# A change to a kernel

A Trainium2 kernel in raw Bass. Each change is traced through the code before it is run; then its result is given, and at the end why.

## The inputs

From the reference program:

~~~python
D_MODEL = 1024
BATCH = 1
SEQ = 256
DEPTH = 2
N_MIXERS = 2
N_A_LAYERS = (DEPTH + 1) // 2
N_B_LAYERS = DEPTH // 2
ATT_HEADS = 16
ATT_KV_HEADS = 4
HEAD_DIM = D_MODEL // ATT_HEADS
GROUP = ATT_HEADS // ATT_KV_HEADS
IDX_HEADS = 8
IDX_DIM = 64
TOPK_MAX = 256
Q_BLOCK = 128
ROPE_THETA = 10000.0
Q_COLS = ATT_HEADS * HEAD_DIM
KV_COLS = ATT_KV_HEADS * HEAD_DIM
IQ_COLS = IDX_HEADS * IDX_DIM
IK_COLS = IDX_DIM
IW_COLS = IDX_HEADS
IN_COLS = Q_COLS + 2 * KV_COLS + IQ_COLS + IK_COLS + IW_COLS
RWKV_HEAD = 64
RWKV_HEADS = D_MODEL // RWKV_HEAD
DECAY_LORA = 64
ICL_LORA = 64
GATE_LORA = 160
LNX_EPS = 64e-5
D_FF = 4 * D_MODEL
NORM_EPS = 1e-6
N_MIXERS_2 = 4
CONV_WIDTH = 3
CONV_DIM = D_MODEL
DIL_WINDOWS = (128, 512, 2048)
DIL_RATES = (1, 4, 16)
DIL_HEADS = 8
DIL_HEAD_DIM = D_MODEL // DIL_HEADS
DIL_DIM = DIL_HEADS * DIL_HEAD_DIM
SWA_HALF = 128
SWA_Q_HEADS = 16
SWA_KV_HEADS = 4
SWA_HEAD_DIM = 64
SWA_DIM = SWA_Q_HEADS * SWA_HEAD_DIM
DIFF_HEADS = 8
def setup_inputs(seed=0):
    out = dict(first_inputs(seed))
    for name, value in second_inputs(seed + 1).items():
        if name != "x":
            out[name + "_2"] = value
    return out
def setup_inputs(seed=0):
    import zlib
    import numpy as np
    out = dict(_drawn_inputs(seed))
    spreads = {}
    factors = {'rwkv_w1': 8.0,
     'rwkv_w2': 8.0,
     'rwkv_a0': 3.184,
     'rwkv_a1': 3.501,
     'rwkv_a2': 3.645,
     'rwkv_k_k': 4.519,
     'rwkv_k_a': 4.311,
     'rwkv_r_k': 3.441,
     'rwkv_lnx_w': 7.426,
     'rwkv_lnx_b': 7.47,
     'norm_g_2': 5.55,
     'final_g_2': 2.829}
    for name, (base, spread) in spreads.items():
        noise = np.random.default_rng([zlib.crc32(name.encode()), seed]).standard_normal(out[name].shape)
        drawn = base * np.exp(spread * noise) if base else spread * noise
        out[name] = __import__('jax').numpy.asarray(drawn.astype(out[name].dtype))
    for name, factor in factors.items():
        out[name] = (out[name] * factor).astype(out[name].dtype)
    return out
~~~

## The kernel

This version passes the check below. Parts that the changes do not touch are left out, as marked.

~~~python
from contextlib import ExitStack
import numpy as np
import concourse.bass as bass
from concourse import mybir
F32 = mybir.dt.float32
F32R = mybir.dt.float32r
BF16 = mybir.dt.bfloat16
ACT = mybir.ActivationFunctionType
ALU = mybir.AluOpType
AX = mybir.AxisListType
P = 128
SEQ = 256
TILES = SEQ // P
D = 1024
KT = D // P
# ... lines 16 to 20 left out
BLOCK = 512
PER_BLOCK = 4
# ... lines 23 to 40 left out
FF_STEPS = FF // BLOCK
# ... lines 42 to 51 left out
STREAM = {}
# ... lines 53 to 55 left out
    STREAM[_name] = _at
# ... lines 57 to 63 left out
def shape_constants():
    p = np.arange(P)
    t = np.arange(SEQ)
    ident = np.eye(P, dtype=np.float32)
# ... lines 68 to 103 left out
def program(nc, A, out):
    parts, _, parts_bf = shape_constants()
    with ExitStack() as keep:
        def sem(name):
            return keep.enter_context(nc.semaphore(name))
        def room(stack):
            return lambda name, shape, dt=F32: stack.enter_context(nc.sbuf_tensor(name, shape, dt))
        sb = room(keep)
        bank = [keep.enter_context(nc.psum_tensor(f"bank{b}", [P, BLOCK], F32)) for b in range(8)]
# ... lines 113 to 124 left out
        w_hi = sb("w_hi", [P, RING, GRAN], F32R)
        w_lo = sb("w_lo", [P, RING, GRAN], F32R)
        X = sb("X", [P, TILES, D])
        n_const = sum(int(np.prod(v.shape[1:])) for v in parts.values())
        n_const_bf = sum(int(np.prod(v.shape[1:])) for v in parts_bf.values())
        const = sb("const", [P, n_const])
        const_bf = sb("const_bf", [P, n_const_bf], BF16)
        gate = sb("gate", [P, 2, D])
        scale_row = sb("scale_row", [P, D])
        pcol = sb("pcol", [P, PARAM_COLS])
        mod_col = sb("mod_col", [P, 2, 2 * KT])
        gain = sb("gain", [P, 2, KT])
# ... lines 137 to 142 stand in the diff
        view, at = {}, 0
        for name, v in parts.items():
            n = int(np.prod(v.shape[1:]))
            view[name] = const[:, at:at + n]
            at += n
        at = 0
# ... lines 149 to 152 left out
        ident, ident_bf, ones, unit = view["ident"], view["ident_bf"], view["ones"], view["unit"]
# ... lines 154 to 163 left out
        xn = scope(xn_plan)
# ... lines 165 to 175 left out
        act_f = sb("act_f", [P, KT, SEQ])
        act_hi, act_lo = [], []
# ... lines 178 to 228 left out
        S = scope(dsa_plan)
# ... lines 230 to 235 left out
        def column(first, n=KT):
            return pcol[:, first:first + n]
        MIXER = [column(KT * l) for l in range(2)]
        MLPN = [column(16 + KT * l) for l in range(2)]
# ... lines 240 to 246 left out
        hi_ready, lo_ready, granule_used = sem("hi_ready"), sem("lo_ready"), sem("granule_used")
# ... lines 248 to 250 left out
        half_ready = sem("half_ready")
        cond_ready = sem("cond_ready")
        squared, rstd_ready, rstd_step = sem("squared"), sem("rstd_ready"), sem("rstd_step")
        xn_ready, turned, f_ready = sem("xn_ready"), sem("turned"), sem("f_ready")
        act_hi_ready, act_lo_ready = sem("act_hi_ready"), sem("act_lo_ready")
        x_updated, x_step = sem("x_updated"), sem("x_step")
# ... lines 257 to 288 left out
        DVE_STEPS = ("own", "turned", "cross", "grow0", "square_t", "keys", "reads", "grow1", "fourth_t", "grow2", "grow3",
                     "grow3_t", "grow4", "grow4_t", "grow5", "u", "w", "carry", "flow", "gain")
        ACT_STEPS = ("tok", "square", "fourth", "eighth", "kept", "half", "taken", "whole", "u", "w", "y")
        def at_pe(it, name):
            return it * len(PE_STEPS) + PE_STEPS.index(name) + 1
        def at_dve(it, name):
# ... lines 295 to 301 stand in the diff
        def turned_units(u):
            return u + max(0, u - KV_HEADS)
        turned_before = turned_units(TILES * KV_HEADS)
        def number(base, k, it, turn=8):
            return base + k if it is None else it * turn + (base + k)
        @block.sync
        def _(sp):
            def load(base, k, src, it=None, turn=8):
                g, slot = number(base, k, it, turn), (base + k) % RING
                if it is not None or g >= RING:
# ... lines 312 to 315 left out
                sp.dma_start(dst, src).then_inc(loaded[slot], 16)
# ... lines 317 to 362 left out
            def store():
                for i in range(TILES):
                    sp.wait_ge(out_ready, i + 1)
                    sp.dma_start(out[0, i * P:(i + 1) * P, :], xn[:, i, :]).then_inc(stored, 16)
                sp.wait_ge(stored, 16 * TILES)
            for i in range(TILES):
                sp.dma_start(X[:, i, :], A["x"][0, i * P:(i + 1) * P, :]).then_inc(x_loaded, 16)
# ... lines 370 to 372 left out
            load_mlp(1)
            load_conv()
            load_dil()
# ... lines 376 to 388 stand in the diff
            def modulation(l):
                w = A["w_mod_2"][l].rearrange("(k p) (n c) -> n k p c", p=P, c=D)
                done = KT * l
                def load(n, k):
                    pool.dma_start(M["mod_w"][:, n, :], w[n, k]).then_inc(mod_loaded[n], 16)
                def take(n, k):
# ... lines 395 to 398 left out
                    else:
                        pool.tensor_tensor(total, total, part, ALU.add).then_inc(mod_used[n], 1)
# ... lines 401 to 412 left out
            def load_lora():
                pool.wait_ge(x_updated, 8)
# ... lines 415 to 421 left out
            def load_g2():
                pool.wait_ge(granule_used, STREAM["rwkv_out"])
# ... lines 424 to 426 left out
            def centre_values(half):
                at = slice(4 * half, 4 * half + 4)
                for h, rows in enumerate((slice(RN, P), slice(0, RN))):
                    v = R["uv"][rows, at, :, h, :].rearrange("p a c n -> p (a c) n")
                    mean = R["v_mean"][rows, at, :].rearrange("p a c -> p (a c)").unsqueeze(2).broadcast_to([RN, 4 * CHUNKS, RN])
                    pool.tensor_tensor(v, v, mean, ALU.add).then_inc(v_centred, 1)
# ... lines 433 to 447 left out
                pool.tensor_tensor(R["kk"][:, at, :], R["kk"][:, at, :], R["sg"][:, at, :], ALU.mult)
# ... lines 449 to 455 left out
            def rwkv():
# ... lines 457 to 462 left out
                pool.tensor_tensor(mixer["a"][:, at, :], mixer["a"][:, at, :], R["kk"][:, at, :], ALU.mult).then_inc(b_late, 1)
# ... lines 464 to 497 left out
                                       mixer["a"][:, :, c * CHUNK:(c + 1) * CHUNK], ALU.mult).then_inc(y_gained, 1)
            def conv_edges():
                pool.wait_ge(x_updated, 16)
# ... lines 501 to 515 stand in the diff
            rstd(5)
            rstd(6)
            rstd(7)
        @block.scalar
        def _(act):
            def split_hi(base, k, it=None, turn=8):
                g, slot = number(base, k, it, turn), (base + k) % RING
                lap = (base + k) // RING + 1
                act.wait_ge(loaded[slot], 16 * lap if it is None else it * (16 * turn // RING) + 16 * lap)
                if it is not None or g >= RING:
                    act.wait_ge(granule_used, g - RING + 1)
                act.activation(w_hi[:, slot, :], raw[:, slot, :], ACT.Copy).then_inc(hi_ready, 1)
            def split_block(base, k0, it=None, turn=8):
                for q in range(PER_BLOCK):
                    split_hi(base, k0 + q, it, turn)
# ... lines 531 to 535 left out
            def square(i, sem_, count):
                act.wait_ge(sem_, count)
                act.activation(xn[:, i, :], X[:, i, :], ACT.Square, accum_out=stat[:, i:i + 1]).then_inc(squared, 1)
# ... lines 539 to 546 stand in the diff
                for b in range(4):
                    act.wait_ge(turned, 4 * n + b + 1)
                    act.activation(act_hi[0][:, 2 * b:2 * b + 2, :].rearrange("p k t -> p (k t)"), bank[4 + b][:, :], ACT.Copy).then_inc(act_hi_ready, 1)
            def rope_move(r, k, src, xs, rot, n, half):
# ... lines 551 to 553 left out
                act.activation(xs[:, slot, 0:n], src, ACT.Copy)
                for first in range(0, P, half):
                    to = first + half if (first // half) % 2 == 0 else first - half
                    mv = act.activation(rot[to:to + half, slot, 0:n], src[first:first + half, :], ACT.Copy)
# ... lines 558 to 570 left out
            def dsa():
# ... lines 572 to 582 left out
                act.wait_ge(granule_used, base + 4)
# ... lines 584 to 592 left out
                act.wait_ge(granule_used, base + 8)
# ... lines 594 to 608 left out
                act.wait_ge(granule_used, base + 12)
                rope_bank(4, 0)
                rope_bank(5, 1)
                act.wait_ge(granule_used, base + 16)
# ... lines 613 to 632 left out
                for u in range(units):
# ... lines 634 to 638 left out
                    if u < PER_BLOCK:
                        split_hi(STREAM["dsa_out"], u)
                round_turned(1)
                split_block(STREAM["dsa_out"], 4)
            def mlp(l):
                base, done = STREAM[f"mlp{l}"], 2 * FF_STEPS * l
# ... lines 645 to 653 stand in the diff
                        act.activation(M["relu"][:, b, :], bank[first_bank + b][:, :], ACT.Relu).then_inc(up_relu, 1)
                def round_mid(it, slot):
                    for b in range(2):
# ... lines 657 to 681 left out
                last = FF_STEPS - 1
# ... lines 683 to 688 left out
            def rwkv_in():
                base = STREAM["rkv"]
                def round_mix(c):
                    for b in range(4):
                        act.wait_ge(mixed, 4 * c + b + 1)
                        act.activation(act_hi[c % 2][:, 2 * b:2 * b + 2, :], act_f[:, 2 * b:2 * b + 2, :], ACT.Copy).then_inc(mix_hi, 1)
                def leave(n):
                    act.wait_ge(granule_used, base + PER_BLOCK * (n + 1))
                    c, half = n // 2, n % 2
                    for j in range(2):
                        src = bank[2 * half + j][:, :]
                        if c < 2:
                            at = 4 * half + 2 * j
                            dst, src = R["rr" if c == 0 else "k"][:, at:at + 2, :], src.rearrange("p (k t) -> p k t", k=2)
                            act.activation(dst, src, ACT.Copy).then_inc(rkv_copied, 1)
# ... lines 704 to 729 left out
                act.activation(R["pinv"][:, :, :], R["kk"][:, :, :], ACT.Square).then_inc(kk_squared, 1)
# ... lines 731 to 736 left out
            def rwkv_mid():
                root(1)
                for pair in range(PAIRS):
                    act.wait_ge(lora2_full, 2 * (pair // 2) + 2)
                    src = slice(pair % 2 * SEQ, (pair % 2 + 1) * SEQ)
# ... lines 742 to 818 left out
            def rwkv_out():
# ... lines 820 to 827 left out
                def round_out(b):
                    act.wait_ge(mixed, 24 + b + 1)
                    act.activation(act_hi[0][:, 2 * b:2 * b + 2, :], act_f[:, 2 * b:2 * b + 2, :], ACT.Copy).then_inc(mix_hi, 1)
# ... lines 831 to 842 left out
            def conv():
# ... lines 844 to 847 left out
                act.wait_ge(x_updated, 18)
# ... lines 849 to 854 left out
                for half in range(2):
                    at = 16 * half
                    split_block(base, at + 4)
                    act.wait_ge(granule_used, base + at + 4)
# ... lines 859 to 869 left out
                    act.wait_ge(granule_used, base + at + 16)
# ... lines 871 to 874 left out
                    for j in range(2):
                        act.wait_ge(conv_y, 2 * half + j + 1)
                        dst = slice(4 * half + 2 * j, 4 * half + 2 * j + 2)
                        act.activation(act_hi[1][:, dst, :], two(C["y"], j), ACT.Copy).then_inc(act_hi_ready, 1)
                split_block(STREAM["conv_out"], 4)
            def dilated():
# ... lines 881 to 884 left out
                with act.Fori(0, 6) as it:
                    for n in range(2):
                        split_block(base, 4 * n + 4, it)
                        act.wait_ge(granule_used, it * 8 + (base + 4 * (n + 1)))
                        for j in range(2):
                            rope_move(it * 4 + (8 + 2 * n + j), 2 * n + j, bank[2 * n + j][:, :], L["xs"], L["rot"], BLOCK, DIL_HD // 2)
                for n in range(4):
# ... lines 892 to 895 left out
                    act.wait_ge(granule_used, base + PER_BLOCK * (13 + n))
# ... lines 897 to 900 left out
                def exps(u):
                    slot, first = u % 2, 2 * (u % 3)
# ... lines 903 to 937 left out
        def _(dve):
            def split_lo(base, k, it=None, turn=8):
                g, slot = number(base, k, it, turn), (base + k) % RING
                dve.wait_ge(hi_ready, g + 1)
                dve.tensor_tensor(w_lo[:, slot, :], raw[:, slot, :], w_hi[:, slot, :].bitcast(F32), ALU.subtract).then_inc(lo_ready, 1)
            def split_block(base, k0, it=None, turn=8):
                for q in range(PER_BLOCK):
                    split_lo(base, k0 + q, it, turn)
            def normalise(n):
                for i in range(TILES):
                    dve.wait_ge(rstd_ready, TILES * n + i + 1)
                    dve.tensor_scalar(xn[:, i, :], X[:, i, :], stat[:, 4 + i:5 + i], None, ALU.mult).then_inc(xn_ready, 1)
            def scale_turned(n, b, dst, g, ready, shift=None, banks=(4, 5, 6, 7)):
                dve.wait_ge(turned, 4 * n + b + 1)
                for kk in range(2):
                    kt = 2 * b + kk
                    src = bank[banks[b]][:, kk * SEQ:(kk + 1) * SEQ]
                    if shift is None:
                        st = dve.tensor_scalar(dst[:, kt, :], src, g[:, kt:kt + 1], None, ALU.mult)
# ... lines 957 to 970 stand in the diff
                    at = (slice(None), slice(2 * b, 2 * b + 2), slice(None))
                    dve.tensor_tensor(act_lo[0][at], bank[4 + b][:, :].rearrange("p (k t) -> p k t", k=2),
                                      act_hi[0][at].bitcast(F32), ALU.subtract).then_inc(act_lo_ready, 1)
            def rope_sum(r, k, dst, xs, rot, table, n):
# ... lines 975 to 983 left out
                dve.tensor_tensor(dst, dst, grp(rot), ALU.add).then_inc(rope_done, 1)
            def add_out(name, n, l=None, tmp=None):
                dve.wait_ge(granule_used, STREAM[name] + PER_BLOCK * (n + 1))
                for i in range(TILES):
                    at = slice(n * BLOCK, (n + 1) * BLOCK)
                    to, src = X[:, i, at], bank[2 * n + i][:, :]
                    if l is not None:
                        step = 4 * l + 2 * n + i
                        if n:
                            dve.wait_ge(x_updated, (18 if l == 0 else 22) + i + 1)
                        dve.tensor_tensor(tmp[:, i, :], src, gate[:, l, at], ALU.mult).then_inc(x_step, 1)
                        dve.wait_ge(x_step, step + 1)
                        src = tmp[:, i, :]
                    dve.tensor_tensor(to, to, src, ALU.add).then_inc(x_updated, 1)
# ... lines 998 to 1004 stand in the diff
                    split_lo(STREAM[following], PER_BLOCK - 1)
            def dsa():
                base = STREAM["dsa"]
                def rope(r, dst, n=BLOCK):
                    rope_sum(r, r, dst, S["xs"], S["rot"], rope64, n)
                normalise(0)
                dve.wait_ge(params_loaded, 16)
                scale_and_split(0, 0, MIXER[0], lag=4)
                split_block(base, 0)
                dve.wait_ge(const_loaded, 32)
                dve.tensor_scalar(less_k_a[:, :], K_A, -1.0, 1.0, ALU.mult, ALU.add).then_inc(less_ready, 1)
# ... lines 1016 to 1023 left out
                for m in range(TILES * IDX_HEADS):
# ... lines 1025 to 1030 left out
                    dve.scalar_tensor_tensor(score[i], relu, S["wi"][:, i, h:h + 1], score[i] if h else causal[:, i, 0:seen(i)],
                                             ALU.mult, ALU.add).then_inc(scored, 1)
# ... lines 1033 to 1046 left out
                for i in range(TILES):
# ... lines 1048 to 1050 left out
                    dve.tensor_tensor(S["bias"][:, i, 0:seen(i)], score[i], causal[:, i, 0:seen(i)], ALU.add).then_inc(selected, 1)
# ... lines 1052 to 1082 left out
                for u in range(units):
# ... lines 1084 to 1090 left out
                    if u < PER_BLOCK:
                        split_lo(STREAM["dsa_out"], u)
                output(units - 1)
                rest_turned(1)
                split_block(STREAM["dsa_out"], 4)
# ... lines 1096 to 1103 stand in the diff
                    for b in range(2):
                        dve.wait_ge(up_relu, it * 2 + (done + b + 1))
                        dve.tensor_tensor(M["sq"][:, b, :], M["relu"][:, b, :], M["relu"][:, b, :], ALU.mult).then_inc(up_sq, 1)
                def rest_mid(it, slot):
                    for b in range(2):
                        at = (slice(None), slot, slice(2 * b, 2 * b + 2), slice(None))
                        dve.wait_ge(mid_hi, it * 2 + (done + b + 1))
                        dve.tensor_tensor(M["lo"][at], M["sq"][:, b, :].rearrange("p (k t) -> p k t", k=2),
                                          M["hi"][at].bitcast(F32), ALU.subtract).then_inc(mid_lo, 1)
                def step(it):
# ... lines 1114 to 1121 left out
                    for q in range(1, PER_BLOCK):
                        split_lo(base, 8 + q, it)
# ... lines 1124 to 1126 left out
                last = FF_STEPS - 1
                square(last)
                split_lo(base, 4 + 8 * last)
                rest_mid(last, 1)
                for q in range(1, PER_BLOCK):
                    split_lo(base, 4 + 8 * last + q)
# ... lines 1133 to 1142 stand in the diff
                dve.wait_ge(mod_full, 3 * l + 1)
                dve.tensor_tensor(mod_col[:, l, :], bank[7][:, 0:2 * KT], B_MOD[l], ALU.add).then_inc(mod_ready, 1)
                dve.wait_ge(mod_ready, 4 * l + 1)
                dve.scalar_tensor_tensor(gain[:, l, :], mod_col[:, l, KT:2 * KT], 1.0, NORM2[l], ALU.add, ALU.mult).then_inc(mod_ready, 1)
                dve.wait_ge(gate_loaded, 32)
                for n, b in enumerate((6, 0)):
                    dve.wait_ge(mod_full, 3 * l + 2 + n)
                    to = gate[:, l, n * BLOCK:(n + 1) * BLOCK]
                    dve.tensor_tensor(to, to, bank[b][:, :], ALU.add).then_inc(mod_ready, 1)
            def rwkv_in():
# ... lines 1153 to 1162 left out
                def rest_part(c, b):
                    dve.wait_ge(mix_hi, 4 * c + b + 1)
                    at = (slice(None), slice(2 * b, 2 * b + 2), slice(None))
                    dve.tensor_tensor(act_lo[c % 2][at], act_f[at], act_hi[c % 2][at].bitcast(F32), ALU.subtract).then_inc(mix_lo, 1)
# ... lines 1167 to 1172 left out
                for b in range(4):
# ... lines 1174 to 1178 left out
                    dve.tensor_tensor(xx[:, at, :], hT[:, at, 0:SEQ], hT[:, at, 1:SEQ + 1], ALU.subtract).then_inc(shifted, 1)
# ... lines 1180 to 1200 left out
                dve.tensor_tensor(R["kk"][:, :, :], R["k"][:, :, :], K_K.unsqueeze(2).broadcast_to([P, PAIRS, SEQ]), ALU.mult).then_inc(kk_made, 1)
                for half in range(2):
                    dve.wait_ge(rkv_copied, 10 + 2 * half)
                    at = slice(4 * half, 4 * half + 4)
                    for h, rows in enumerate((slice(RN, P), slice(0, RN))):
                        dve.tensor_reduce(R["v_mean"][rows, at, :].rearrange("p a c -> p (a c)"),
                                          R["uv"][rows, at, :, h, :].rearrange("p a c n -> p (a c) n"), AX.X, ALU.add).then_inc(v_step, 1)
# ... lines 1208 to 1213 left out
            def rwkv_mid():
# ... lines 1215 to 1218 left out
                for half in range(2):
# ... lines 1220 to 1225 left out
                    dve.tensor_tensor(sg[:, at, :], cum[:, at, :], sg[:, at, :], ALU.subtract).then_inc(cum_less, 1)
                for b in range(4):
# ... lines 1228 to 1230 left out
                    dve.tensor_tensor(R["kk"][:, at, :], R["kk"][:, at, :], bank[b][:, :].rearrange("p (k t) -> p k t", k=2), ALU.mult).then_inc(kk_ready, 1)
# ... lines 1232 to 1235 left out
                dve.tensor_tensor(mixer["a"][:, at, :], mixer["a"][:, at, :], R["kk"][:, at, :], ALU.mult).then_inc(b_ready, 1)
            def scan_loop():
# ... lines 1238 to 1250 left out
                    dve.tensor_tensor(R["kk"][:, at, :], R["kk"][:, at, :], R["sg"][:, at, :], ALU.mult)
# ... lines 1252 to 1256 left out
                for it in range(SCAN_TURNS):
# ... lines 1258 to 1261 left out
                    def grow(u, name):
                        product(u, name)
                        q = scan[u]["q"][:, :, :]
                        dve.tensor_tensor(q, q, tiles(4 * u + 1), ALU.add).then_inc(sc_dve[u], 1)
                    for u in range(2):
# ... lines 1267 to 1274 left out
                        dve.tensor_tensor(q, n, all_tiles(unit), ALU.add).then_inc(sc_dve[u], 1)
# ... lines 1276 to 1316 left out
                    for u in range(2):
# ... lines 1318 to 1321 left out
                        dve.tensor_tensor(r, r, bank[4 * u + 1][:, 0:6 * CHUNK].rearrange("p (a t) -> p a t", a=2), ALU.add).then_inc(sc_dve[u], 1)
                        product(u, "flow")
                        dve.tensor_tensor(R["kk"][:, at, CHUNK:3 * CHUNK].rearrange("p a (c t) -> p a c t", c=2),
                                          bank[4 * u + 2][:, 0:4 * CHUNK].rearrange("p (a c t) -> p a c t", a=2, c=2),
                                          unit.unsqueeze(1).unsqueeze(1).broadcast_to([P, 2, 2, RN]), ALU.add).then_inc(sc_dve[u], 1)
                        dve.tensor_tensor(R["g"][:, at, 0:3, :], bank[4 * u + 3][:, 0:6 * CHUNK].rearrange("p (a c t) -> p a c t", a=2, c=3),
                                          R["pc"][:, at, 0:3].unsqueeze(3).broadcast_to([P, 2, 3, RN]), ALU.mult).then_inc(sc_dve[u], 1)
            def rwkv_out():
# ... lines 1330 to 1332 left out
                def add_y(c):
                    dve.wait_ge(y_full, c)
                    dve.tensor_tensor(Y[:, :, c, :], Y[:, :, c, :], rows(2 + c % 2), ALU.add).then_inc(y_ready, 1)
# ... lines 1336 to 1339 left out
                for c in range(1, CHUNKS - 1):
# ... lines 1341 to 1344 left out
                    dve.tensor_tensor(st, st, G[:, :, c, :], ALU.add).then_inc(chain_ready, 1)
# ... lines 1346 to 1350 left out
                dve.tensor_scalar(per_head[:, :], bank[4][0:HEADS, 0:SEQ], 1.0 / RN, LNX_EPS, ALU.mult, ALU.add).then_inc(sums_ready, 1)
# ... lines 1352 to 1356 left out
                def rest_out(b):
                    at = (slice(None), slice(2 * b, 2 * b + 2), slice(None))
                    dve.wait_ge(mix_hi, 12 + b + 1)
                    dve.tensor_tensor(act_lo[0][at], act_f[at], act_hi[0][at].bitcast(F32), ALU.subtract).then_inc(mix_lo, 1)
                dve.wait_ge(y_gained, CHUNKS)
                for b in range(4):
                    at = slice(2 * b, 2 * b + 2)
                    dve.wait_ge(spread_full, b + 1)
                    dve.tensor_tensor(act_f[:, at, :], R["pinv"][:, at, :], bank[4 + b][:, :].rearrange("p (k t) -> p k t", k=2), ALU.mult).then_inc(out_step, 1)
                    dve.wait_ge(out_step, b + 1)
                    dve.tensor_tensor(act_f[:, at, :], act_f[:, at, :], mixer["vT"][:, at, :], ALU.add).then_inc(mixed, 1)
# ... lines 1368 to 1372 left out
            def mid_norm():
                dve.wait_ge(scale_loaded, 16)
                for i in range(TILES):
                    dve.wait_ge(rstd_ready, TILES * 4 + i + 1)
                    dve.scalar_tensor_tensor(X[:, i, :], X[:, i, :], stat[:, 4 + i:5 + i], scale_row[:, :], ALU.mult, ALU.mult).then_inc(x_updated, 1)
            def conv():
                base = STREAM["conv"]
                dve.wait_ge(x_updated, 18)
# ... lines 1381 to 1388 left out
                for half in range(2):
# ... lines 1390 to 1392 left out
                    dve.wait_ge(granule_used, base + at + 8)
# ... lines 1394 to 1399 left out
                    for w in range(3):
                        for f in range(4):
                            kt = 4 * half + f
# ... lines 1403 to 1409 left out
                    dve.wait_ge(granule_used, base + at + 12)
# ... lines 1411 to 1421 left out
                    for j in range(2):
                        dve.wait_ge(act_hi_ready, 4 * 5 + 2 * half + j + 1)
                        dst = slice(4 * half + 2 * j, 4 * half + 2 * j + 2)
                        dve.tensor_tensor(act_lo[1][:, dst, :], two(C["y"], j), act_hi[1][:, dst, :].bitcast(F32), ALU.subtract).then_inc(act_lo_ready, 1)
                split_block(STREAM["conv_out"], 4)
                take_out("conv_out", "dil", 0, C["tmp"])
            def dilated():
# ... lines 1429 to 1440 left out
                def maxima(u):
                    slot, first = u % 2, 2 * (u % 3)
# ... lines 1443 to 1446 left out
                    dve.tensor_reduce(LA["mx"][:, slot, 1:2], bank[first + 1][:, 0:SEQ], AX.X, ALU.max).then_inc(max_ready, 1)
                    dve.wait_ge(max_ready, 8 + u + 1)
                    dve.tensor_scalar(LA["nb"][:, slot:slot + 1], LA["mx"][:, slot, 0:1], LA["mx"][:, slot, 1:2], -DIL_HD ** -0.5, ALU.max, ALU.mult).then_inc(nb_ready, 1)
                def join(u):
# ... lines 1451 to 1455 left out
                    dve.tensor_tensor(rden[:, 0:1], den[:, 0:1], den[:, 1:2], ALU.add).then_inc(probs_sum, 1)
                    dve.wait_ge(probs_sum, 2 * u + 1)
                    dve.reciprocal(rden[:, 1:2], rden[:, 0:1])
                    dve.tensor_tensor(p[:, 0, :], p[:, 0, :], p[:, 2, :], ALU.add).then_inc(probs_sum, 1)
# ... lines 1460 to 1478 left out
            def final_norm():
                dve.wait_ge(scale_loaded, 32)
                for i in range(TILES):
                    dve.wait_ge(rstd_ready, TILES * 7 + i + 1)
                    dve.scalar_tensor_tensor(xn[:, i, :], X[:, i, :], stat[:, 4 + i:5 + i], scale_row[:, :], ALU.mult, ALU.mult).then_inc(out_ready, 1)
# ... lines 1484 to 1495 left out
        def _(pe):
            def token_granule(g, slot, hi, lo, kts, n, banks, first, last, used=True):
# ... lines 1498 to 1507 left out
                mm.then_inc(granule_used, 1)
            def feature_granule(g, slot, hi, lo, q, banks, groups=range(4), inc=True):
                if inc:
                    pe.wait_ge(lo_ready, g + 1)
                for f in groups:
                    dst = banks[f // 2][:, (f % 2) * SEQ:(f % 2 + 1) * SEQ]
                    for kk in range(2):
                        kt = 2 * q + kk
                        at = slice(kk * BLOCK + f * P, kk * BLOCK + (f + 1) * P)
                        begin = q == 0 and kk == 0 and f % 2 == 0
                        end = q == PER_BLOCK - 1 and kk == 1
                        pe.matmul(dst, w_hi[:, slot, at], hi[:, kt, :], start=begin, stop=False, skip_group_check=True)
                        pe.matmul(dst, w_hi[:, slot, at], lo[:, kt, :], start=False, stop=False, skip_group_check=True)
                        mm = pe.matmul(dst, w_lo[:, slot, at], hi[:, kt, :], start=False, stop=end, skip_group_check=True)
                if inc:
                    mm.then_inc(granule_used, 1)
                return mm
            def token_block(base, k0, hi, lo, banks, it=None):
                for q in range(PER_BLOCK):
                    token_granule(number(base, k0 + q, it), (base + k0 + q) % RING, hi, lo, (2 * q, 2 * q + 1), BLOCK,
                                  banks, q == 0, q == PER_BLOCK - 1)
# ... lines 1529 to 1548 stand in the diff
                            wait_act(s, q)
# ... lines 1550 to 1555 stand in the diff
                base = STREAM["dsa"]
                hi, lo = act_hi[0], act_lo[0]
                def block(k0, banks):
                    for q in range(PER_BLOCK):
                        if k0 == 0:
                            wait_act(0, q)
                        feature_granule(base + k0 + q, (base + k0 + q) % RING, hi, lo, q, banks)
                turn(0, xn, 0)
                pe.wait_ge(f_ready, 4)
                pe.wait_ge(idx_w_loaded, 16)
                for kt in range(KT):
# ... lines 1567 to 1574 left out
                for q in range(PER_BLOCK):
# ... lines 1576 to 1579 left out
                    for i in range(TILES):
                        for kk in range(2):
                            kt = 2 * q + kk
# ... lines 1583 to 1589 left out
                    mm.then_inc(granule_used, 1)
# ... lines 1591 to 1652 left out
                    if u >= 1:
                        values(u - 1)
                    turn_probs(u)
# ... lines 1656 to 1670 stand in the diff
                        pe.wait_ge(lo_ready, g + 1)
                        if q % 2 == 0:
                            pe.wait_ge(mid_lo, it * 2 + (done + q // 2 + 1))
                        for i in range(TILES):
                            x_hi, x_lo = (m[:, slot, q, i * P:(i + 1) * P] for m in (M["hi"], M["lo"]))
                            for n in range(2):
                                at = slice(n * BLOCK, (n + 1) * BLOCK)
                                dst = bank[2 + 2 * i + n][:, :]
                                pe.matmul(dst, x_hi, w_hi[:, at_slot, at], start=first and q == 0, stop=False, skip_group_check=True)
                                pe.matmul(dst, x_hi, w_lo[:, at_slot, at], start=False, stop=False, skip_group_check=True)
                                mm = pe.matmul(dst, x_lo, w_hi[:, at_slot, at], start=False, stop=last and q == PER_BLOCK - 1,
                                               skip_group_check=True)
                        mm.then_inc(granule_used, 1)
# ... lines 1684 to 1693 left out
            def modulation(l):
# ... lines 1695 to 1700 left out
                for n, b in enumerate((6, 0)):
                    at = 2 * D + n * BLOCK
                    pe.matmul(bank[b][:, :], ones, M["mod_all"][:, at:at + BLOCK], start=True, stop=True).then_inc(mod_full, 1)
# ... lines 1704 to 1710 stand in the diff
                            if at == 0 and kt % 2 == 0:
                                pe.wait_ge(mixed, 4 * (3 + m) + kt // 2 + 1)
                            mm = pe.matmul(bank[4 + m][0:width, (at > 0) * SEQ:((at > 0) + 1) * SEQ],
                                           R[("w1", "a1", "g1")[m]][:, kt, at:at + width], act_f[:, kt, :],
                                           start=kt == 0, stop=kt == KT - 1)
                    mm.then_inc(lora_full, 1)
                pe.wait_ge(lora_loaded, 16 * 6)
                for n in range(6):
                    c = n // 2
                    hi, lo, banks = act_hi[c % 2], act_lo[c % 2], (bank[2 * (n % 2)], bank[2 * (n % 2) + 1])
# ... lines 1721 to 1777 left out
            def scan_loop():
                tiles = [(p, c, h) for p in range(2) for c in range(CHUNKS) for h in range(2)]
                for it in range(SCAN_TURNS):
# ... lines 1781 to 1784 left out
                    def kk(u, p, c, h):
# ... lines 1786 to 1917 left out
            def rwkv_out():
# ... lines 1919 to 1930 left out
                for c in range(1, CHUNKS):
                    if c > 1:
                        pe.wait_ge(chain_ready, c - 1)
                    if c < CHUNKS - 1:
                        chunk_products(c - 1, chunk(R["kk"], c), states(c)).then_inc(chain_full, 1)
# ... lines 1936 to 1948 left out
                for n in range(2):
                    for q in range(PER_BLOCK):
                        if n == 0:
                            pe.wait_ge(mix_lo, 12 + q + 1)
# ... lines 1953 to 1962 stand in the diff
                            pe.wait_ge(left, count)
                        for q in range(PER_BLOCK):
                            if n == half == 0:
# ... lines 1966 to 1968 left out
                pe.wait_ge(conv_x, 2)
                pe.wait_ge(conv_t, 2)
                out_linear("conv_out", 5, 1)
# ... lines 1972 to 1978 stand in the diff
                        for q in range(PER_BLOCK):
                            wait_act(6, q)
                            feature_granule(number(base, 4 * n + q, it), (base + 4 * n + q) % RING, hi, lo, q, (bank[2 * n], bank[2 * n + 1]))
# ... lines 1982 to 1988 left out
                def logits(u):
                    h, i, first = u // TILES, u % TILES, 2 * (u % 3)
# ... lines 1991 to 2063 left out
~~~

## The check

Each version is built for the chip and then run in the instruction-level simulator with its race detector on. The run must end, and the outputs must be finite and agree with the reference within bounds. A version can fail by a data race, a semaphore race, a deadlock, NaN or inf, wrong values, a read of memory that it has not written, or a refusal by the build. The simulator fills memory that was never written with NaN and refuses most reads of bytes that still belong to an earlier tile.

## Change 1, to the kernel above

~~~diff
--- before.py
+++ after.py
@@ -137,6 +137,7 @@
         c_col = sb("c_col", [P, KT])
         stat = sb("stat", [P, 8])
         half_neg = sb("half_neg", [P, 1])
+        minus_one = sb("minus_one", [P, 1])
         less_k_a = sb("less_k_a", [P, KT])
         per_head = sb("per_head", [HEADS, SEQ])
         root_head = sb("root_head", [HEADS, SEQ])
@@ -295,7 +296,7 @@
             return it * len(DVE_STEPS) + DVE_STEPS.index(name) + 1
         def at_act(it, name):
             return it * len(ACT_STEPS) + ACT_STEPS.index(name) + 1
-        MLP_TURN = (4, 5, 2, 3)
+        MLP_TURN = (4, 5, 0, 1)
         block = keep.enter_context(nc.Block())
         def seen(i):
             return (i + 1) * P
@@ -376,13 +377,13 @@
             store()
         @block.gpsimd
         def _(pool):
-            def rstd(n):
+            def rstd(n, power=half_neg):
                 for i in range(TILES):
                     count = TILES * n + i + 1
                     pool.wait_ge(squared, count)
                     pool.tensor_scalar(stat[:, 2 + i:3 + i], stat[:, i:i + 1], 1.0 / D, EPS, ALU.mult, ALU.add).then_inc(rstd_step, 1)
                     pool.wait_ge(rstd_step, count)
-                    pool.tensor_tensor(stat[:, 4 + i:5 + i], stat[:, 2 + i:3 + i], half_neg[:, 0:1], ALU.pow).then_inc(rstd_ready, 1)
+                    pool.tensor_tensor(stat[:, 4 + i:5 + i], stat[:, 2 + i:3 + i], power[:, :], ALU.pow).then_inc(rstd_ready, 1)
             def key_zeros():
                 pool.memset(S["kiT"][:, :, :], 0.0).then_inc(k_zero, 1)
                 pool.memset(S["kT"][:, :, :, :], 0.0).then_inc(k_zero, 1)
@@ -501,15 +502,16 @@
                 pool.memset(C["t"][:, :, 0:1], 0.0).then_inc(conv_edge, 1)
                 pool.memset(C["t"][:, :, SEQ + 1:SEQ + 2], 0.0).then_inc(conv_edge, 1)
             pool.memset(half_neg[:, :], -0.5).then_inc(half_ready, 1)
-            pool.wait_ge(half_ready, 1)
+            pool.memset(minus_one[:, :], -1.0).then_inc(half_ready, 1)
+            pool.wait_ge(half_ready, 2)
             rstd(0)
             key_zeros()
-            rstd(1)
+            rstd(1, minus_one)
             modulation(0)
             rstd(2)
             load_lora()
             rwkv()
-            rstd(3)
+            rstd(3, minus_one)
             modulation(1)
             rstd(4)
             conv_edges()
@@ -539,8 +541,8 @@
             def squares(*updated):
                 for i in range(TILES):
                     square(i, x_updated, updated[i])
-            def round_f(f):
-                for b in range(4):
+            def round_f(f, first=0, last=4):
+                for b in range(first, last):
                     act.wait_ge(f_ready, 4 * f + b + 1)
                     act.activation(act_hi[0][:, 2 * b:2 * b + 2, :], act_f[:, 2 * b:2 * b + 2, :], ACT.Copy).then_inc(act_hi_ready, 1)
             def round_turned(n):
@@ -645,9 +647,12 @@
                 if l:
                     act.wait_ge(spread_full, 4)
                     act.dma_start(scale_row[:, :], A["final_norm"].partition_broadcast(P)).then_inc(scale_loaded, 16)
-                split_block(base, 0)
+                split_hi(base, 0)
+                round_f(1 + l, 0, 2)
+                for q in range(1, PER_BLOCK):
+                    split_hi(base, q)
+                round_f(1 + l, 2, 4)
                 squares(*((3, 4) if l == 0 else (11, 12)))
-                round_f(1 + l)
                 def relu(it, first_bank):
                     act.wait_ge(granule_used, it * 8 + (base + (4 if isinstance(it, int) and it == 0 else 0)))
                     for b in range(2):
@@ -957,14 +962,21 @@
                     else:
                         st = dve.tensor_scalar(dst[:, kt, :], src, g[:, kt:kt + 1], shift[:, kt:kt + 1], ALU.mult, ALU.add)
                 st.then_inc(ready, 1)
-            def scale_and_split(n, s, g, shift=None, lag=1, **where):
+            def rest_f(s, b):
+                dve.wait_ge(act_hi_ready, 4 * s + b + 1)
+                at = (slice(None), slice(2 * b, 2 * b + 2), slice(None))
+                dve.tensor_tensor(act_lo[0][at], act_f[at], act_hi[0][at].bitcast(F32), ALU.subtract).then_inc(act_lo_ready, 1)
+            def scale_and_split(n, s, g, shift=None, lag=1):
                 for b in range(4 + lag):
                     if b < 4:
-                        scale_turned(n, b, act_f, g, f_ready, shift, **where)
+                        scale_turned(n, b, act_f, g, f_ready, shift)
                     if b >= lag:
-                        dve.wait_ge(act_hi_ready, 4 * s + b - lag + 1)
-                        at = (slice(None), slice(2 * (b - lag), 2 * (b - lag) + 2), slice(None))
-                        dve.tensor_tensor(act_lo[0][at], act_f[at], act_hi[0][at].bitcast(F32), ALU.subtract).then_inc(act_lo_ready, 1)
+                        rest_f(s, b - lag)
+            def mlp_half(l, half):
+                for b in (2 * half, 2 * half + 1):
+                    scale_turned(2 + 2 * l, b, act_f, MLPN[l], f_ready, banks=MLP_TURN)
+                for b in (2 * half, 2 * half + 1):
+                    rest_f(2 + l, b)
             def rest_turned(s):
                 for b in range(4):
                     dve.wait_ge(act_hi_ready, 4 * s + b + 1)
@@ -998,7 +1010,10 @@
             def take_out(name, following, l=None, tmp=None):
                 add_out(name, 0, l, tmp)
                 if following:
-                    for q in range(PER_BLOCK - 1):
+                    split_lo(STREAM[following], 0)
+                    if following in ("mlp0", "mlp1"):
+                        mlp_half(int(following == "mlp1"), 0)
+                    for q in range(1, PER_BLOCK - 1):
                         split_lo(STREAM[following], q)
                 add_out(name, 1, l, tmp)
                 if following:
@@ -1096,8 +1111,7 @@
                 take_out("dsa_out", "mlp0")
             def mlp(l, following):
                 base, done = STREAM[f"mlp{l}"], 2 * FF_STEPS * l
-                normalise(1 + 2 * l)
-                scale_and_split(2 + 2 * l, 2 + l, MLPN[l], banks=MLP_TURN)
+                mlp_half(l, 1)
                 def square(it):
                     if not isinstance(it, int) or it > 0:
                         dve.wait_ge(mid_lo, it * 2 + done)
@@ -1133,10 +1147,11 @@
                 for q in range(PER_BLOCK - 1):
                     split_lo(STREAM[following], q)
                 dve.wait_ge(granule_used, base + 8 * FF_STEPS)
+                dve.wait_ge(rstd_ready, TILES * (2 + 2 * l))
                 for i in range(TILES):
                     for n in range(2):
                         to = X[:, i, n * BLOCK:(n + 1) * BLOCK]
-                        dve.tensor_tensor(to, to, bank[2 + 2 * i + n][:, :], ALU.add).then_inc(x_updated, 1)
+                        dve.scalar_tensor_tensor(to, bank[2 + 2 * i + n][:, :], stat[:, 4 + i:5 + i], to, ALU.mult, ALU.add).then_inc(x_updated, 1)
                 split_lo(STREAM[following], PER_BLOCK - 1)
                 modulation(l)
             def modulation(l):
@@ -1529,20 +1544,30 @@
             def feature_block(base, k0, hi, lo, banks, it=None):
                 for q in range(PER_BLOCK):
                     feature_granule(number(base, k0 + q, it), (base + k0 + q) % RING, hi, lo, q, banks)
-            def turn(n, src, ready=None, banks=(4, 5, 6, 7)):
+            def turn(n, src, ready=None):
                 for i in range(TILES):
                     if ready is not None:
                         pe.wait_ge(xn_ready, ready + i + 1)
                     for b in range(4):
                         for kk in range(2):
                             kt = 2 * b + kk
-                            mm = pe.transpose(bank[banks[b]][:, (kk * TILES + i) * P:(kk * TILES + i + 1) * P],
+                            mm = pe.transpose(bank[4 + b][:, (kk * TILES + i) * P:(kk * TILES + i + 1) * P],
                                               src[:, i, kt * P:(kt + 1) * P], ident)
+                        if i == TILES - 1:
+                            mm.then_inc(turned, 1)
+            def mlp_turn(l, half):
+                for i in range(TILES):
+                    pe.wait_ge(x_updated, 8 * l + 2 * half + i + 1)
+                    for b in (2 * half, 2 * half + 1):
+                        for kk in range(2):
+                            kt = 2 * b + kk
+                            mm = pe.transpose(bank[MLP_TURN[b]][:, (kk * TILES + i) * P:(kk * TILES + i + 1) * P],
+                                              X[:, i, kt * P:(kt + 1) * P], ident)
                         if i == TILES - 1:
                             mm.then_inc(turned, 1)
             def wait_act(s, q):
                 pe.wait_ge(act_lo_ready, 4 * s + q + 1)
-            def out_linear(name, s, u=0):
+            def out_linear(name, s, u=0, following=None):
                 for b in range(2):
                     for q in range(PER_BLOCK):
                         if b == 0 and s is not None:
@@ -1550,6 +1575,8 @@
                         g = STREAM[name] + PER_BLOCK * b + q
                         token_granule(g, g % RING, act_hi[u], act_lo[u], (2 * q, 2 * q + 1), BLOCK,
                                       (bank[2 * b][:, :], bank[2 * b + 1][:, :]), q == 0, q == PER_BLOCK - 1)
+                        if b == 1 and q == 0 and following is not None:
+                            mlp_turn(following, 0)
             def init():
                 pe.wait_ge(ident_loaded, 16)
             def dsa():
@@ -1656,15 +1683,15 @@
                 values(units - 1)
                 pe.wait_ge(o_ready, units)
                 turn(1, S["o"])
-                out_linear("dsa_out", 1)
+                out_linear("dsa_out", 1, following=0)
             def mlp(l):
                 base, done = STREAM[f"mlp{l}"], 2 * FF_STEPS * l
                 hi, lo = act_hi[0], act_lo[0]
-                pe.wait_ge(x_updated, 4 + 8 * l)
-                turn(2 + 2 * l, xn, TILES * (1 + 2 * l), MLP_TURN)
                 for q in range(PER_BLOCK):
                     wait_act(2 + l, q)
                     feature_granule(base + q, (base + q) % RING, hi, lo, q, (bank[6], bank[7]))
+                    if q == 0:
+                        mlp_turn(l, 1)
                 def down(it, k0, slot, first, last):
                     for q in range(PER_BLOCK):
                         g, at_slot = it * 8 + (base + k0 + q), (base + k0 + q) % RING
@@ -1704,7 +1731,7 @@
                 pe.wait_ge(mod_ready, 4 * (l + 1))
             def rwkv_in():
                 base = STREAM["rkv"]
-                turn(3, xn, 2 * TILES)
+                turn(3, xn, TILES)
                 def lora(m, names):
                     for at, width in names:
                         for kt in range(KT):
@@ -1953,10 +1980,12 @@
                         g = STREAM["rwkv_out"] + PER_BLOCK * n + q
                         token_granule(g, g % RING, act_hi[0], act_lo[0], (2 * q, 2 * q + 1), BLOCK,
                                       (bank[2 * n][:, :], bank[2 * n + 1][:, :]), q == 0, q == PER_BLOCK - 1)
+                        if n == 1 and q == 0:
+                            mlp_turn(1, 0)
             def conv():
                 base = STREAM["conv"]
                 hi, lo = act_hi[0], act_lo[0]
-                turn(5, xn, 4 * TILES)
+                turn(5, xn, 2 * TILES)
                 for half in range(2):
                     for n, (left, count) in enumerate(((conv_x, 1), (conv_t, 1), (conv_b, 1), (conv_z, 2))):
                         if half:
@@ -1972,7 +2001,7 @@
             def dilated():
                 base = STREAM["dil"]
                 hi, lo = act_hi[0], act_lo[0]
-                turn(6, xn, 5 * TILES)
+                turn(6, xn, 3 * TILES)
                 with pe.Fori(0, 6) as it:
                     for n in range(2):
                         pe.wait_ge(rope_x, it * 4 + (6 + 2 * n))
~~~

### Trace

1. Hunks in diff order.
 - New SBUF buffer `minus_one` [P,1].
 - `MLP_TURN` becomes (4,5,0,1).
 - `rstd` takes a `power` operand.
 - The pool memsets `minus_one`, waits `half_ready` 2, and gives rstd(1) and rstd(3) the power -1.
 - `round_f` takes a range of b.
 - Scalar `mlp` interleaves `split_hi(base, 0)`, `round_f(1 + l, 0, 2)`, the other splits, `round_f(1 + l, 2, 4)` and the squares.
 - Vector gains `rest_f` and `mlp_half`.
 - `take_out` runs `mlp_half(l, 0)` after the first split. It touches act_f, act_hi[0], act_lo[0] and banks 4, 5.
 - Vector `mlp` drops `normalise` and runs `mlp_half(l, 1)`.
 - The final add becomes `scalar_tensor_tensor` with stat, after a new `rstd_ready` wait.
 - Tensor gains `mlp_turn`, which reads X. It is called after granule b=1, q=0 of the output product and after up granule q=0.
 - The `ready` arguments of `turn` drop to TILES, 2*TILES and 3*TILES.

2. Algebra. Is it legal to drop the row scale before the product? The MLP path is `ACT.Relu`, then `M["sq"]` = relu*relu, then a linear product. A positive row factor r leaves as r squared. With ms = stat/D + EPS, r squared is ms to the power -1, which rstd(1) and rstd(3) now give. `scale_turned` for the MLP has no shift, so no additive term spoils it. The final line computes bank * stat + X. Values hold.

3. `minus_one`. Written by the pool memset, which increments `half_ready` to 2; the same queue waits for 2 before rstd(0). `power[:, :]` is [P,1], like the slice it replaces. Operands are all SBUF, so GpSimd may read them.

4. `stat[:, 4+i]` lifetime. rstd(1) writes it, and Vector waits `rstd_ready` TILES*(2+2l): 4 for l=0, 8 for l=1, exactly the totals after rstd(1) and rstd(3). rstd(2) overwrites the column only after new squares, which follow the updated X rows and so follow the reads. That wait also orders the squares' reads of X before the in-place update. In the new add one input is PSUM and one is SBUF, which the Trainium skill's PSUM page allows on VectorE.

5. Counts. The remaining `normalise` calls for turns are 0, 2, 5, 6, giving `xn_ready` 2, 4, 6, 8. Turns 3, 5, 6 wait (3,4), (5,6), (7,8). These agree. `turned`: turn(0) reaches 4, turn(1) 8, mlp_turn(0,0) 9 and 10, mlp_turn(0,1) 11 and 12; `scale_turned(2, b)` waits 9+b. For l=1 the values are 17 to 20. `f_ready` for f=1 runs 5 to 8 and `act_hi_ready` for s=2 runs 9 to 12. All match.

6. Banks. mlp_turn(0,0) writes 4 and 5. Their last readers were `round_turned(1)` and `rest_turned(1)`; the b=0 pass waits `act_lo_ready` 5 to 8, which closes those reads. mlp_turn(0,1) writes 0 and 1 after `x_updated` 3 and 4, later than the bank 0 and 1 adds. The first up block writes 6, 7. Down starts on 2 to 5 after `mid_lo`, by which time the scaled halves have been consumed. No bank conflict appears.

7. Deadlock around the first half. Vector's `add_out("dsa_out", 0)` waits `granule_used` dsa_out+4, met by b=0, and yields `x_updated` 1, 2. Tensor finishes granule b=1, q=0 (`granule_used` dsa_out+5), then mlp_turn(0,0) waits 1 and 2. RING's value is in a left-out line, but four dsa_out splits happen before any dsa_out granule is used, so RING is at least 4. `split_hi(mlp0, 0)` waits at most dsa_out+8-4+1 = dsa_out+5, already reached. Vector then gets `turned` 9, 10, Scalar gets `f_ready` 5, 6, and Vector gets `act_hi_ready` 9, 10. Later, Tensor's up q=0 needs `act_lo_ready` 9, and mlp_turn(0,1) needs `x_updated` 4; neither waits in a ring.

8. Buffer reuse in that half. Are act_hi[0] and act_lo[0] free when `round_f(1, 0, 2)` writes them? `out_linear("dsa_out", 1, following=0)` has u=0 and passes `act_hi[u], act_lo[u], (2 * q, 2 * q + 1)` to each granule. So pass b=1 reads chunks kt 0,1 at q=0, kt 2,3 at q=1, kt 4,5 at q=2 and kt 6,7 at q=3. mlp_turn(0,0) stands after q=0 only.
 - b=0: Scalar writes `act_hi[0][:, 0:2, :]` after `f_ready` 5, behind `turned` 9, which is behind granule q=0 in Tensor's program order. The Trainium skill's tensor page says matmuls start and complete in program order, so this chunk is safe.
 - b=1: Scalar writes `act_hi[0][:, 2:4, :]` after `f_ready` 6. That comes from `scale_turned(2, 1)`, which waits `turned` 10, raised by a transpose before granule q=1. Granule q=1 then reads kt 2,3.

9. Is there another edge from granule q=1 (`granule_used` dsa_out+6) to that write? Scalar's queue before it: `split_block(STREAM["dsa_out"], 4)` waits at most dsa_out+4 with RING 4; `split_hi(base, 0)` at most dsa_out+5; the next split, which would wait dsa_out+6, comes after `round_f(1 + l, 0, 2)`. A larger RING makes these waits weaker. Vector's queue: add_out(0) waits dsa_out+4, `split_lo(mlp0, 0)` waits `hi_ready` from the same split, and `scale_turned` waits `turned` 9, 10. None reaches dsa_out+6. The write of kt 2,3 is unordered against Tensor's reads of the old attention output.

10. The low part likewise: `rest_f(2, 1)` writes `act_lo[0][:, 2:4, :]` after `act_hi_ready` 10 only, while granule q=1 reads `x_lo` for kt 2,3. The body of `token_granule` is left out, but its arguments fix which chunks it multiplies. The missing order does not depend on timing: no printed wait orders the pair on any schedule.

11. The other places. rwkv_out repeats the pattern: act_hi[0], act_lo[0], kts (2q, 2q+1), and mlp_turn(1,0) after n=1, q=0. Its second-pass q=1 is exposed to `round_f(2, 0, 2)` the same way. The second halves, kt 4 to 7, come after `x_updated` 3 and 4, hence after dsa_out+8, and are clean.

12. Weighing. Algebra, counts, banks, stat lifetime and progress hold. The forecast rests on chunk kt 2,3 of act_hi[0] and act_lo[0] being overwritten with MLP input while the second half of the attention output product may still read it. The race detector should meet this first; wrong values could follow if the overwrite wins. A data race is forecast.

Verdict before the run: it fails with a data race (chance of passing: 6 in 100).

### Result

The version failed with a data race.

~~~text
RaceCondition: Single-core race (core 0)
WRITE(act_hi0) without proper synchronization with prior op READ(act_hi0) which is PE instruction #646, but this WRITE is only synchronized with PE instructions through #644.
Prior Instruction I-4769 :  PE Matmult out=[dt.float32@bank2_set:[[512, 128], [1, 512]]] in=[dt.float32r@w_lo_set+1024:[[4096, 128], [1, 512]], dt.float32r@act_hi0_set+512:[[2048, 128], [1, 128]]] start_tensor_calc=False stop_tensor_calc=False tile_size=(128, 128) tile_position=(0, 0) 
Current Instruction I-1090 : ACT Activation wait:S[f_ready]>=6 out=[dt.float32r@act_hi0_set+512:[[2048, 128], [1, 512]]] in=[dt.float32@act_f_set+512:[[2048, 128], [1, 512]], 0, 1, 0] func=ActivationFunctionType.Copy  update:S[act_hi_ready]++1
~~~

## Trying a fix

Steps 8 and 9 found it: act_hi0_set+512 is kt 2, read into bank2 by PE #646 in granule q=1, while I-1090's `f_ready` 6 covers only #644. Step 11's rwkv_out copy needs the same cure: raise `turned` after that granule.

~~~diff
--- before.py
+++ after.py
@@ -1576,5 +1576,5 @@
                         token_granule(g, g % RING, act_hi[u], act_lo[u], (2 * q, 2 * q + 1), BLOCK,
                                       (bank[2 * b][:, :], bank[2 * b + 1][:, :]), q == 0, q == PER_BLOCK - 1)
-                        if b == 1 and q == 0 and following is not None:
+                        if b == 1 and q == 1 and following is not None:
                             mlp_turn(following, 0)
             def init():
@@ -1981,5 +1981,5 @@
                         token_granule(g, g % RING, act_hi[0], act_lo[0], (2 * q, 2 * q + 1), BLOCK,
                                       (bank[2 * n][:, :], bank[2 * n + 1][:, :]), q == 0, q == PER_BLOCK - 1)
-                        if n == 1 and q == 0:
+                        if n == 1 and q == 1:
                             mlp_turn(1, 0)
             def conv():
~~~

Both early chunks, kt 0 to 3, are then read before `turned` rises, which orders the `act_hi` and `act_lo` overwrites. Granule q=1 needs only splits queued before `take_out`, so no wait ring should form; in rwkv_out those splits are left out but likely. Counts and space stay the same. The remaining risk is a fault that this race hid, such as scope aliasing or the bounds under the algebra. Chance of passing: 87 in 100.

The patched version passed the check.

The pass confirms that the race is gone and that Tensor still progresses; the version was not run on a chip. The patch cures the fault in both products, though the rwkv_out hunk was not tested alone. It gives up placing the first-half transposes before granule q=1. Those of b=0 needed no delay, since step 8 found kt 0 and 1 safe. The forecast's rwkv_out splits were a stated guess at left-out lines.

## Why change 1 failed

The rule comes from the code and the message: bytes of a buffer may be rewritten only by a write that is ordered after their last read. Before the change the MLP's transposes stood behind the whole of `out_linear` in Tensor's queue, and `pe.wait_ge(x_updated, 4 + 8 * l)` implied the same order.

A chip could be harmed too: the Trainium skill's architecture page calls unsynced concurrent access to one memory a real hazard.

The trace in hindsight. The forecast was right. Steps 8 and 9 decided it: Scalar's earlier waits reach at most dsa_out+5, one granule short of the last read of kt 2,3.

Step 5's later `normalise` calls, step 4's later squares, step 6's banks for the later up products, step 10's `token_granule` body and the base spacing in step 7 rest on left-out lines.

The `act_lo` race of step 10 and the rwkv_out twin of step 11 were not reported separately. The patched version has neither: `mlp_turn` stands behind granule q=1 in both products, and `rest_f` waits for the `act_hi` write that follows it. The pass supports steps 2 to 7 in the simulator.

To carry over. When the next layer's input preparation is moved between the granules of a product that still reads the same operand buffer, check for each chunk that the write is ordered after the last granule reading it. A wait on a later Tensor matmul or transpose does that, as in the patch; a wait on transposes issued before that granule does not.
